# A change to a kernel

A Trainium2 kernel in raw Bass. Each change is traced through the code before it is run; then its result is given, and at the end why.

## The inputs

From the reference program:

~~~python
D_MODEL = 1024
BATCH = 1
SEQ = 256
DEPTH = 2
N_MIXERS = 2
N_DIFF = (DEPTH + 1) // 2
N_RET = DEPTH // 2
DA_HEADS = 8
DA_HEAD_DIM = 64
DA_V_DIM = 2 * DA_HEAD_DIM
Q_BLOCK = 128
RET_HEADS = 4
RET_DK = 256
RET_DV = 512
RET_CHUNK = 128
N_EXPERTS = 64
TOP_K = 8
N_GROUPS = 8
TOPK_GROUPS = 4
EXPERT_FF = 256
SHARED_FF = 256
ROUTED_SCALE = 2.5
DISPATCH_BLOCK = 128
EPS = 1e-6
kernel_name = "hybrid_diffattn_retnet_moe_adaln"
_drawn_inputs = setup_inputs
def setup_inputs(seed: int = 0) -> dict:
    key = jax.random.key(seed)
    ks = jax.random.split(key, 25)
    D, F, SF, E = D_MODEL, EXPERT_FF, SHARED_FF, N_EXPERTS
    nrm = lambda k, shape, s: jax.random.normal(k, shape, jnp.float32) * s
    gain = lambda k, shape: 1.0 + 0.02 * jax.random.normal(k, shape, jnp.float32)
    ret_in = 2 * RET_HEADS * RET_DK + 2 * RET_HEADS * RET_DV
    return {
        "x": nrm(ks[0], (BATCH, SEQ, D), 1.0),
        "c": nrm(ks[1], (BATCH, D), 1.0),
        "norm_mix": gain(ks[2], (DEPTH, D)),
        "norm_ffn": gain(ks[3], (DEPTH, D)),
        "ada_w": nrm(ks[4], (DEPTH, D, 6 * D), 0.5 * D ** -0.5),
        "ada_b": nrm(ks[5], (DEPTH, 6 * D), 0.02),
        "da_w_in": nrm(ks[6], (N_DIFF, D, 6 * DA_HEADS * DA_HEAD_DIM), D ** -0.5),
        "da_w_out": nrm(ks[7], (N_DIFF, DA_HEADS * DA_V_DIM, D), (DA_HEADS * DA_V_DIM) ** -0.5),
        "da_lq1": nrm(ks[8], (N_DIFF, DA_HEAD_DIM), 0.1),
        "da_lk1": nrm(ks[9], (N_DIFF, DA_HEAD_DIM), 0.1),
        "da_lq2": nrm(ks[10], (N_DIFF, DA_HEAD_DIM), 0.1),
        "da_lk2": nrm(ks[11], (N_DIFF, DA_HEAD_DIM), 0.1),
        "da_subln": gain(ks[12], (N_DIFF, DA_V_DIM)),
        "ret_w_in": nrm(ks[13], (N_RET, D, ret_in), D ** -0.5),
        "ret_w_out": nrm(ks[14], (N_RET, RET_HEADS * RET_DV, D), (RET_HEADS * RET_DV) ** -0.5),
        "ret_gn": gain(ks[15], (N_RET, RET_HEADS * RET_DV)),
        "router_w": nrm(ks[16], (DEPTH, D, E), D ** -0.5),
        "router_b": nrm(ks[17], (DEPTH, E), 0.01),
        "exp_w1": nrm(ks[18], (DEPTH, E, D, F), D ** -0.5),
        "exp_w3": nrm(ks[19], (DEPTH, E, D, F), D ** -0.5),
        "exp_w2": nrm(ks[20], (DEPTH, E, F, D), F ** -0.5),
        "sh_w1": nrm(ks[21], (DEPTH, D, SF), D ** -0.5),
        "sh_w3": nrm(ks[22], (DEPTH, D, SF), D ** -0.5),
        "sh_w2": nrm(ks[23], (DEPTH, SF, D), SF ** -0.5),
        "final_norm": gain(ks[24], (D,)),
    }
def setup_inputs(seed=0):
    import zlib
    import numpy as np
    out = dict(_drawn_inputs(seed))
    spreads = {}
    factors = {'da_lk1': 4.382, 'da_lq2': 4.776, 'ret_gn': 6.727, 'final_norm': 2.847}
    for name, (base, spread) in spreads.items():
        noise = np.random.default_rng([zlib.crc32(name.encode()), seed]).standard_normal(out[name].shape)
        drawn = base * np.exp(spread * noise) if base else spread * noise
        out[name] = __import__('jax').numpy.asarray(drawn.astype(out[name].dtype))
    for name, factor in factors.items():
        out[name] = (out[name] * factor).astype(out[name].dtype)
    return out
~~~

## The kernel

This version passes the check below. Parts that the changes do not touch are left out, as marked.

~~~python
import math
from contextlib import ExitStack
import concourse.bass as bass
from concourse import mybir
F32 = mybir.dt.float32
BF16 = mybir.dt.bfloat16
F32R = mybir.dt.float32r
I32 = mybir.dt.int32
ALU = mybir.AluOpType
ACT = mybir.ActivationFunctionType
AX_X = mybir.AxisListType.X
P = 128
EPS = 1e-6
RING = 12
TW = 2048
SLOTS = 64
DA_HEADS, DA_DH = 8, 64
RET_HEADS, RET_DK = 4, 256
GROUPS, TOPG, TOPK = 8, 4, 8
ROUTED_SCALE = 2.5
FAR = 1e30
LATER = [(1, s) for s in range(4)] + [(0, s) for s in range(2, 6)] + [(1, 4), (1, 5)]
AT_PROJ = [2, 5, 8, 11]
AT_ITEM = [1, 3, 6, 9, 12, 15]
def plan_stream():
    later = [[("ada", l, 4 * s + q) for q in range(4)] for l, s in LATER]
    order = [("ada", 0, i) for i in range(8)]
# ... lines 28 to 41 left out
def trunk(nc, x, c, norm_mix, norm_ffn, ada_w, ada_b, da_w_in, da_w_out, da_lq1, da_lk1, da_lq2, da_lk2,
          da_subln, ret_w_in, ret_w_out, ret_gn, router_w, router_b, exp_w1, exp_w3, exp_w2,
          sh_w1, sh_w3, sh_w2, final_norm, out):
    _, T, D = x.shape
    TC, KD = T // P, D // P
    E = router_w.shape[2]
    PAIRS = E // 2
    NH = D // 512
    LAM_INIT = 0.8 - 0.6 * math.exp(-0.3 * 0)
    DEPTH = 2
    DA_ITEMS = 2 * DA_HEADS
    order, MOE0 = plan_stream()
# ... lines 54 to 56 left out
    with ExitStack() as ctx:
        def sb(name, shape, dt=F32):
            return ctx.enter_context(nc.sbuf_tensor(name, shape, dt))
        def sb2(name, width):
            with nc.sbuf_tensor(name + "_r", [P, width], F32R) as as_f32r:
                pass
            return sb(name, [P, width]), as_f32r
        def sem(name):
            return ctx.enter_context(nc.semaphore(name))
        ring, ring_r = zip(*(sb2(f"ring{i}", 2 * TW) for i in range(RING // 2)))
        X = sb("X", [P, TC, D])
# ... lines 68 to 75 left out
        ident = sb("ident", [P, P])
# ... lines 77 to 82 left out
        before = sb("before", [P, GROUPS, GROUPS])
        mod_T = sb("mod_T", [P, DEPTH, 6, KD])
        cT = sb("cT", [P, KD])
        cs = sb("cs", [P, KD])
        cb = sb("cb", [P, KD, 32])
# ... lines 88 to 99 left out
        rs = sb("rs", [P, 16])
        banks = [ctx.enter_context(nc.psum_tensor(f"bank{i}", [P, 512], F32)) for i in range(8)]
        mod_dram = nc.dram_tensor("mod_dram", [DEPTH, 6, D], F32, kind="Internal").ap()
# ... lines 103 to 136 left out
        parts = arena[:, 0:3072].bitcast(BF16).rearrange("p (c r d) -> p c r d", c=TC, r=3)
        xg = arena[:, 8736:9760].rearrange("p (k n) -> p k n", k=KD)
        y = arena_r[:, 3072:5120].rearrange("p (r d) -> p r d", r=2)
        S = arena_r[:, 5120:5376]
# ... lines 141 to 184 left out
        sumsq, meansq, root, h_ready, h_turned, hT_act, hT_dve, hT_rounded, hT_split = (
            sem(n) for n in ("sumsq", "meansq", "root", "h_ready", "h_turned", "hT_act", "hT_dve", "hT_rounded", "hT_split"))
# ... lines 187 to 192 left out
        lam_sums, lam_exp = sem("lam_sums"), sem("lam_exp")
        decay_arg, decay_exp, decay_ready = sem("decay_arg"), sem("decay_exp"), sem("decay_ready")
        out_done, x_new = sem("out_done"), sem("x_new")
        part_hi, rest_ready, part_mid, parts_ready = (sem(n) for n in ("part_hi", "rest_ready", "part_mid", "parts_ready"))
        scoresT_ready, weights_ready = sem("scoresT_ready"), sem("weights_ready")
        logits_done, scores_ready, chosen_ready, ranks_done, route_ready = (
            sem(n) for n in ("logits_done", "scores_ready", "chosen_ready", "ranks_done", "route_ready"))
        sh_up, sh_silu, sh_ready, sh_down = (sem(n) for n in ("sh_up", "sh_silu", "sh_ready", "sh_down"))
        U = [{n: sem(f"{n}{l}") for n in (
            "cols_ready", "onehot_ready", "gathered", "xg_lo", "xg_hi", "S_turned", "w_ready", "up_done", "silu_done",
            "eh_ready", "eh_turned", "ehT_ready", "combined", "S_ready", "down0", "down1", "y_hi", "bank0_read",
            "bank1_read")}
            for l in range(DEPTH)]
        routed_done = sem("routed_done")
        dve_step = sem("dve_step")
        written = sem("written")
        def tile_src(key):
            kind, l, i = key
            if kind == "ada":
                s, q = i // 4, i % 4
                return ada_w[l].rearrange("(p k) n -> p k n", k=KD)[:, :, s * D + q * 256:s * D + q * 256 + 256]
            if kind == "mix_in":
                w = (da_w_in if l == 0 else ret_w_in)[0]
                return w.rearrange("(p k) n -> p k n", k=KD)[:, :, i * 256:(i + 1) * 256]
            if kind == "mix_out":
                w = (da_w_out if l == 0 else ret_w_out)[0]
                return w[i * 256:(i + 1) * 256, :].rearrange("(b p) n -> p b n", p=P)
            w = (sh_w1, sh_w3, sh_w2)[i][l]
            return w.rearrange("(p k) n -> p k n", k=KD) if i < 2 else w.rearrange("(p b) n -> p b n", b=2)
        def slot(n):
            return ring[n % RING // 2][:, (n % 2) * TW:(n % 2 + 1) * TW]
        def slot_r(n):
            return ring_r[n % RING // 2][:, (n % 2) * TW:(n % 2 + 1) * TW]
        def tile_in(n):
            return slot(n).rearrange("p (k n) -> p k n", k=KD)
        def tile_out(n):
            return slot(n).rearrange("p (b n) -> p b n", b=2)
        def arrived(eng, n):
            eng.wait_ge(landed[n % RING], 16 * loads[n])
        split = [("mix_in", 0, i) for i in range(12)] + [("mix_out", 0, i) for i in range(4)] + [("shared", 0, i) for i in range(2)]
        split += [("mix_in", 1, i) for i in range(24)] + [("mix_out", 1, i) for i in range(8)] + [("shared", 1, i) for i in range(2)]
        def parts_of(key):
            kind, l, i = key
            hi, lo = high[kind, l][i % 2], slot_r(where[key])
            if kind == "mix_out":
                return [a.rearrange("p (b n) -> p b n", b=2) for a in (hi, lo)]
            return [a.rearrange("p (k n) -> p k n", k=KD) for a in (hi, lo)]
        block = ctx.enter_context(nc.Block())
        @block.sync
        def _(sp):
            def load(n, src):
                out_rows = order[n][0] == "mix_out" or order[n][0:3:2] == ("shared", 2)
                sp.dma_start(tile_out(n) if out_rows else tile_in(n), src).then_inc(landed[n % RING], 16)
            def load_expert(l, t, e):
                n = MOE0[l] + t
                w = (exp_w1, exp_w3, exp_w1, exp_w3, exp_w2, exp_w2)[t % 6][l][bass.ds(e + (0, 0, 1, 1, 0, 1)[t % 6], 1), :, :]
                if t % 6 < 4:
                    sp.dma_start(tile_in(n), w.rearrange("o (p k) n -> p (o k) n", k=KD)).then_inc(landed[n % RING], 16)
                else:
                    sp.dma_start(tile_out(n), w.rearrange("o (p b) n -> p (o b) n", b=2)).then_inc(landed[n % RING], 16)
            units = [sp.alloc_register(f"sp_units{l}") for l in range(DEPTH)]
            def pair_used(l, t, q):
                if t == 0:
                    sp.reg_add(units[l], units[l], sp.value_load(npass[0:1, bass.ds(q, 1)], min_val=1, max_val=4))
                if t in (0, 4):
                    sp.wait_ge(U[l]["up_done" if t == 0 else "down1"], sp.snap(units[l], min_val=1, max_val=128))
            at = 0
            for l in range(DEPTH):
                for n in range(at, MOE0[l] + RING):
                    m = n - RING
                    if m >= 0 and order[m][0] == "expert":
                        pair_used(l - 1, (n - at) % 6, PAIRS - 2 + (n - at) // 6)
                    if order[n][0] == "pad":
                        continue
                    if m >= 0 and order[m][0] != "expert":
                        sp.wait_ge(tiles_used, sum(order[i][0] != "expert" for i in range(m + 1)))
                    if n < MOE0[l]:
                        load(n, tile_src(order[n]))
                    else:
                        load_expert(l, n - MOE0[l], 2 * ((n - MOE0[l]) // 6))
                sp.wait_ge(route_ready, l + 1)
                sp.reg_mov(units[l], 0)
                with sp.Fori(0, PAIRS // 2 - 1) as it:
                    for t in range(RING):
                        pair_used(l, t % 6, it * 2 + t // 6)
                        load_expert(l, t, it * 4 + 4 + 2 * (t // 6))
                at = MOE0[l] + 3 * E
# ... lines 280 to 282 left out
            def step(ins):
                ins.then_inc(pool_step, 1)
                steps[0] += 1
                pool.wait_ge(pool_step, steps[0])
# ... lines 287 to 313 left out
            def store_rows(l, first, at, count):
                pool.wait_ge(rows_ready, at + count)
                for q in range(4):
                    pool.dma_start(mod_dram[l, first:first + count].rearrange("s (q n) -> q s n", q=4)[q:q + 1],
                                   mrow[32 * q:32 * q + 1, at:at + count, :]).then_inc(rows_stored, 16)
            def spread(l, s, done):
                pool.dma_start(gains[:, s, :], mod_dram[l, s:s + 1, :].broadcast_to([P, D])).then_inc(done, 16)
            def turn_mods(l, first):
                pool.dma_start(mod_T[:, l, first:first + 2, :],
                               mod_dram[l, first:first + 2].rearrange("s (p k) -> p s k", k=KD)
                               ).then_inc(mod_T_in[2 * l + first // 3], 16)
# ... lines 325 to 381 left out
        def _(act):
# ... lines 383 to 389 left out
            def release(k):
                act.sem_inc(tiles_used, k)
            norms = [0]
            def norm_stats():
                n = norms[0]
                for tc in range(TC):
                    if n == 0:
                        act.wait_ge(x_in, 16)
                    else:
                        act.wait_ge(x_new, TC * (n - 1) + tc + 1)
                    nc.scalar.activation(h[:, tc, :], X[:, tc, :], ACT.Square, accum_out=ss[:, tc:tc + 1]
                                         ).then_inc(sumsq, 1)
                act.wait_ge(meansq, n + 1)
                nc.scalar.activation(rs[:, 0:TC], ss[:, 0:TC], ACT.Sqrt).then_inc(root, 1)
                norms[0] += 1
            def evict_hT():
                n = norms[0] - 1
                act.wait_ge(mod_T_in[n], 1 if n == 0 else 16)
                for m in (0, 2):
                    act.wait_ge(h_turned, 4 * n + m + 1)
                    for kk in range(2):
                        k = 2 * m + kk
                        ins = nc.scalar.activation(hT_full[:, k, :], banks[m][:, T * kk:T * kk + T], ACT.Identity,
                                                   scale=mod_T[:, n // 2, 3 * (n % 2) + 1, k:k + 1],
                                                   bias=mod_T[:, n // 2, 3 * (n % 2), k:k + 1])
                    ins.then_inc(hT_act, 1)
                for m in range(4):
                    if m % 2 == 0:
                        act.wait_ge(hT_act, 2 * n + m // 2 + 1)
                    else:
                        act.wait_ge(hT_dve, 2 * n + m // 2 + 1)
                    nc.scalar.copy(hT_hi[:, 2 * m:2 * m + 2, :], hT_full[:, 2 * m:2 * m + 2, :]).then_inc(hT_rounded, 1)
            def round_w(*key):
                if key in split:
                    arrived(act, where[key])
                    nc.scalar.copy(high[key[0:2]][key[2] % 2], slot(where[key])).then_inc(w_hi, 1)
            norm_stats()
            for hd in range(RET_HEADS):
                log_g = math.log1p(-(2.0 ** (-5.0 - hd)))
                act.wait_ge(decay_arg, hd + 1)
                nc.scalar.activation(decay[:, hd, :], decay[:, hd, :], ACT.Exp, scale=log_g).then_inc(decay_exp, 1)
            act.wait_ge(lam_sums, 1)
            nc.scalar.activation(lexp[:, :], lsum[:, :], ACT.Exp).then_inc(lam_exp, 1)
# ... lines 433 to 435 left out
            proj = [0]
            def evict_proj(dst, func=None):
                act.wait_ge(proj_done, proj[0] + 1)
                src = banks[3 + proj[0] % 4][:, :].rearrange("p (m t) -> p m t", m=2)
                if func is None:
                    nc.scalar.copy(dst, src).then_inc(proj_out, 1)
                else:
                    nc.scalar.activation(dst, src, func).then_inc(proj_out, 1)
                proj[0] += 1
                release(1)
            def mixer_out(l, tiles):
                for i in range(tiles):
                    act.wait_ge(out_done, (0 if l == 0 else 4) + i + 1)
                    release(1)
                    round_w("mix_out", l, i + 2)
            def moe(l):
# ... lines 452 to 454 left out
                round_w("shared", l, 1)
                nc.scalar.copy(parts[:, :, 0, :], h).then_inc(part_hi, 1)
                act.wait_ge(logits_done, l + 1)
                nc.scalar.activation(scoreT, banks[2][:, 0:T], ACT.Sigmoid).then_inc(scoresT_ready, 1)
                act.wait_ge(rest_ready, l + 1)
                nc.scalar.copy(parts[:, :, 1, :], h).then_inc(part_mid, 1)
                act.wait_ge(sh_up, l + 1)
                nc.scalar.activation(sg, banks[0][:, :], ACT.Silu).then_inc(sh_silu, 1)
                release(2)
                act.wait_ge(sh_down, l + 1)
                release(MOE0[l] - where["shared", l, 2])
                act.wait_ge(route_ready, l + 1)
                u = U[l]
                unit = act.alloc_register(f"act_unit{l}")
                act.reg_mov(unit, 0)
                with act.Fori(0, PAIRS) as q:
                    n = act.value_load(npass[0:1, bass.ds(q, 1)], min_val=1, max_val=4)
                    with act.Fori(0, n) as i:
                        g = act.snap(unit, min_val=0, max_val=127)
                        act.wait_ge(u["gathered"], g * 2 + 1)
                        for k in range(4):
                            ins = nc.scalar.activation(xg[:, k, :], banks[2][:, P * k:P * k + P], ACT.Identity,
                                                       scale=mod_T[:, l, 4, k:k + 1], bias=mod_T[:, l, 3, k:k + 1])
                        ins.then_inc(u["xg_lo"], 1)
                        act.wait_ge(u["up_done"], g + 1)
                        nc.scalar.activation(sg[:, 0:256], banks[1][:, 0:256], ACT.Silu).then_inc(u["silu_done"], 1)
                        act.wait_ge(u["eh_turned"], g + 1)
                        nc.scalar.copy(ehT, banks[2][:, 0:256].rearrange("p (b n) -> p b n", b=2)).then_inc(u["ehT_ready"], 1)
                        for hf in range(NH):
                            act.wait_ge(u[f"down{hf}"], g + 1)
                            nc.scalar.copy(y[:, 0, 512 * hf:512 * hf + 512], banks[hf][:, :]).then_inc(u["y_hi"], 1)
                        act.reg_add(unit, unit, 1)
            def evict_aT(n):
                act.wait_ge(a_turned, n + 1)
                W = P * (1 + n % 2)
                nc.scalar.copy(da_aT[:, n % 2, 0:1 + n % 2, :], banks[5 + n % 2][:, 0:W].rearrange("p (b q) -> p b q", q=P)
                               ).then_inc(aT_ready, 1)
            def square_o(n):
                act.wait_ge(o_ready, n + 1)
                if n >= 2:
                    act.wait_ge(o_sumsq, n - 1)
                nc.scalar.activation(da_junk[:, n % 2, :], da_o[:, n % 2, n // 2, :], ACT.Square,
                                     accum_out=ss[:, DA_HEADS * (n % 2) + n // 2:DA_HEADS * (n % 2) + n // 2 + 1]
                                     ).then_inc(o_sumsq, 1)
# ... lines 499 to 528 left out
            for n in range(2 * DA_HEADS):
                W = P * (1 + n % 2)
# ... lines 531 to 534 left out
                for m in range(2):
                    nc.scalar.activation(da_s[:, n % 2, m, 0:W], da_s[:, n % 2, m, 0:W], ACT.Exp, scale=0.125,
                                         bias=soft[:, 0, n, m:m + 1], accum_out=soft[:, 1, n, m:m + 1]).then_inc(exp_done, 1)
                if n >= 1:
                    evict_aT(n - 1)
# ... lines 540 to 546 left out
            act.wait_ge(o_meansq, 1)
            nc.scalar.activation(rs[:, :], ss[:, :], ACT.Sqrt).then_inc(o_root, 1)
            round_w("mix_out", 0, 1)
            act.wait_ge(ada_done, 2 + len(LATER))
# ... lines 551 to 582 left out
            act.wait_ge(o_meansq, 2)
            nc.scalar.activation(rs[:, 0:8], ss[:, 0:8], ACT.Sqrt).then_inc(o_root, 1)
            round_w("mix_out", 1, 0)
            for g in range(4):
# ... lines 587 to 592 left out
            norm_stats()
            for tc in range(TC):
                act.wait_ge(h_ready, 2 * 4 + tc + 1)
                act.dma_start(out[0, P * tc:P * (tc + 1), :], h[:, tc, :]).then_inc(written, 16)
            act.wait_ge(written, 16 * TC)
        @block.tensor
        def _(pe):
            def ada(l, s, bank):
                tiles = [where["ada", l, 4 * s + q] for q in range(4)]
                for n in tiles:
                    arrived(pe, n)
                for k in range(KD):
                    for q in range(4):
                        ins = nc.tensor.matmul(bank[32 * q:32 * q + 32, :],
                                               cb[:, k, :], tile_in(tiles[q])[:, k, :], start=(k == 0), stop=(k == KD - 1))
                ins.then_inc(ada_done, 1)
            norms = [0]
            def turn_h():
                pe.wait_ge(h_ready, TC * (norms[0] + 1))
                for m in range(4):
                    for kk in range(2):
                        for tc in range(TC):
                            ins = nc.tensor.transpose(
                                banks[m][:, T * kk + P * tc:T * kk + P * tc + P],
                                h[:, tc, :].rearrange("t (p k) -> t k p", k=KD)[:, 2 * m + kk, :], ident[:, :])
                    ins.then_inc(h_turned, 1)
                norms[0] += 1
            def hT_there():
                pe.wait_ge(hT_split, 4 * norms[0])
            def product(out, a, b, first, last):
                for i, (x1, x2) in enumerate(((0, 0), (0, 1), (1, 0))):
                    ins = nc.tensor.matmul(out, a[x1], b[x2], start=(first and i == 0), stop=(last and i == 2),
                                           skip_group_check=True)
                return ins
            def w_there(*key):
                pe.wait_ge(w_lo, split.index(key) + 1)
            hTs = (hT_hi, hT_lo)
            proj = [0]
            def project(l, i, token_major):
# ... lines 632 to 643 left out
                proj[0] += 1
            def mix_out(l, tiles, src):
                for i in range(tiles):
                    w_there("mix_out", l, i)
                    ws = parts_of(("mix_out", l, i))
                    pe.wait_ge(oT_split, (i + 1 if l == 0 else 4 + i // 2 + 1))
                    for b in range(2):
                        for tc in range(TC):
# ... lines 652 to 657 left out
            def moe(l):
# ... lines 659 to 688 left out
                w = tile_out(where["shared", l, 2])
# ... lines 690 to 697 left out
                def combine(tc, last=False):
                    for hf in range(NH):
                        for r in range(2):
                            ins = nc.tensor.matmul(banks[4 + NH * tc + hf][:, :], S[:, P * tc:P * tc + P],
                                                   y[:, r, 512 * hf:512 * hf + 512], start=False, stop=(last and r == 1),
                                                   skip_group_check=True)
                    return ins
# ... lines 705 to 709 left out
                with pe.Fori(0, PAIRS // 2) as it:
                    for pair in range(2):
# ... lines 712 to 714 left out
                        def arrived_now(t):
                            pe.wait_ge(landed[(t0 + t) % RING], it * 16 + 16 * loads[t0 + t])
                        n = pe.value_load(npass[0:1, bass.ds(it * 2 + pair, 1)], min_val=1, max_val=4)
                        with pe.Fori(0, n):
                            g = pe.snap(unit, min_val=0, max_val=127)
                            pe.wait_ge(u["onehot_ready"], g + 1)
                            for half in range(2):
                                if half == 1:
                                    pe.wait_ge(u["bank0_read"], g + 1)
                                for kk in range(4):
                                    for tc in range(TC):
                                        for r in range(3):
                                            ins = nc.tensor.matmul(
                                                banks[2 - 2 * half][:, P * kk:P * kk + P],
                                                parts[:, tc, r, :].rearrange("t (p k) -> t k p", k=KD)[:, 4 * half + kk, :],
                                                Pg[:, tc, :], start=(tc == 0 and r == 0), stop=(tc == TC - 1 and r == 2))
                                ins.then_inc(u["gathered"], 1)
                            pe.wait_ge(u["S_ready"], g + 1)
                            for tc in range(TC):
                                nc.tensor.matmul(banks[3][:, P * tc:P * tc + P], Pg[:, tc, :], ident16[:, :],
                                                 start=True, stop=True)
                            for tc in range(TC):
                                ins = nc.tensor.matmul(
                                    banks[3][:, T:T + 6], Pg[:, tc, :],
                                    wparts[:, tc].rearrange("p e r -> p (e r)")[:, bass.ds(it * 12 + 6 * pair, 6)],
                                    start=(tc == 0), stop=(tc == TC - 1))
                            ins.then_inc(u["S_turned"], 1)
                            pe.wait_ge(u["bank1_read"], g + 1)
                            for k in range(KD):
                                if k % 4 == 0:
                                    pe.wait_ge(u["xg_lo" if k == 0 else "xg_hi"], g + 1)
                                for j in range(2):
                                    if k == 0:
                                        arrived_now(2 * j)
                                        arrived_now(2 * j + 1)
                                    ins = nc.tensor.matmul(banks[1][SLOTS * j:SLOTS * (j + 1), :],
                                                           xg[:, k, SLOTS * j:SLOTS * (j + 1)], w13[j][:, k, :, :],
                                                           start=(k == 0), stop=(k == KD - 1))
                            ins.then_inc(u["up_done"], 1)
                            combine(0)
                            pe.wait_ge(u["eh_ready"], g + 1)
# ... lines 756 to 760 left out
                            for hf in range(NH):
                                for b in range(2):
                                    for j in range(2):
                                        if hf == 0 and b == 0:
                                            arrived_now(4 + j)
                                        ins = nc.tensor.matmul(banks[hf][SLOTS * j:SLOTS * (j + 1), :],
                                                               ehT[:, b, SLOTS * j:SLOTS * (j + 1)],
                                                               w2[j][:, b, 512 * hf:512 * hf + 512], start=(b == 0), stop=(b == 1))
                                ins.then_inc(u["down0" if hf == 0 else "down1"], 1)
                            pe.reg_add(unit, unit, 1)
                total = pe.snap(unit, min_val=PAIRS, max_val=128)
# ... lines 772 to 788 left out
            def later(k):
                if k >= 2:
                    pe.wait_ge(bank_rows_read, k - 1)
                ada(*LATER[k], banks[7 * (1 - k % 2)][:, 0:256])
# ... lines 793 to 798 left out
            def scores(n):
                hd, qb = n // 2, n % 2
                if n >= 2:
                    pe.wait_ge(s_ready, n - 1)
                for m in range(2):
                    ins = nc.tensor.matmul(banks[1 + 2 * (n % 2) + m][:, 0:P * (1 + qb)],
                                           qT[64 * m:64 * m + 64, hd, P * qb:P * qb + P],
                                           kT[64 * m:64 * m + 64, hd, 0:P * (1 + qb)], start=True, stop=True)
                ins.then_inc(scored, 1)
            def turn_a(n):
                pe.wait_ge(a_ready, n + 1)
                if n >= 2:
                    pe.wait_ge(o_ready, n - 1)
                for kb in range(1 + n % 2):
                    ins = nc.tensor.transpose(banks[5 + n % 2][:, P * kb:P * kb + P], da_a[:, n % 2, P * kb:P * kb + P], ident[:, :])
                ins.then_inc(a_turned, 1)
            def attend(n):
                hd, qb = n // 2, n % 2
                pe.wait_ge(aT_ready, n + 1)
                for kb in range(1 + qb):
                    ins = nc.tensor.matmul(banks[5 + n % 2][:, T:T + P], da_aT[:, n % 2, kb, :], da_v[:, kb, P * hd:P * hd + P],
                                           start=(kb == 0), stop=(kb == qb))
                ins.then_inc(pv_done, 1)
# ... lines 822 to 847 left out
            def ret_scores(hd):
                if hd >= 2:
                    pe.wait_ge(s_ready, DA_ITEMS + hd - 1)
                bank = banks[hd % 2]
                for kk in range(2):
                    nc.tensor.matmul(bank[:, 0:T], kT[:, 2 * hd + kk, 0:P], qT[:, 2 * hd + kk, :], start=(kk == 0), stop=(kk == 1))
                for kk in range(2):
                    ins = nc.tensor.matmul(bank[:, T:T + P], kT[:, 2 * hd + kk, P:T], qT[:, 2 * hd + kk, P:T],
                                           start=(kk == 0), stop=(kk == 1))
                ins.then_inc(scored, 1)
            def ret_attend(hd):
                pe.wait_ge(s_ready, DA_ITEMS + hd + 1)
                v = [ret_v[:, jb, 512 * hd:512 * hd + 512] for jb in range(2)]
                if hd >= 1:
                    pe.wait_ge(o_ready, DA_ITEMS + 2 * hd - 1)
                nc.tensor.matmul(banks[5][:, :], ret_s[:, 0:P], v[0], start=True, stop=True).then_inc(pv_done, 1)
                if hd >= 1:
                    pe.wait_ge(o_ready, DA_ITEMS + 2 * hd)
                nc.tensor.matmul(banks[6][:, :], ret_s[:, P:T], v[0], start=True, stop=False)
                nc.tensor.matmul(banks[6][:, :], ret_s[:, T:T + P], v[1], start=False, stop=True).then_inc(pv_done, 1)
# ... lines 868 to 884 left out
        def _(dve):
            steps = [0]
            def step(ins):
                ins.then_inc(dve_step, 1)
                steps[0] += 1
                dve.wait_ge(dve_step, steps[0])
            dve.wait_ge(c_silu, 1)
            nc.vector.tensor_copy(cb[:, :, :], cs[:, :].unsqueeze(2).to_broadcast([P, KD, 32])).then_inc(cb_ready, 1)
            dve.wait_ge(consts_in, 16 * 5)
            step(nc.vector.tensor_tensor(lprod, lvec[:, 0:4:2, :], lvec[:, 1:4:2, :], ALU.mult))
            nc.vector.tensor_reduce(lsum[:, :], lprod, AX_X, ALU.add).then_inc(lam_sums, 1)
            nc.vector.tensor_scalar(subs[:, :], subg[:, :], 1.0 - LAM_INIT, None, ALU.mult)
            norms = [0]
            def norm_root(last=False):
                n = norms[0]
                dve.wait_ge(sumsq, TC * (n + 1))
                nc.vector.tensor_scalar(ss[:, 0:TC], ss[:, 0:TC], 1.0 / D, EPS, ALU.mult, ALU.add).then_inc(meansq, 1)
                dve.wait_ge(root, n + 1)
                step(nc.vector.reciprocal(rs[:, 0:TC], rs[:, 0:TC]))
                if not last:
                    for tc in range(TC):
                        nc.vector.tensor_scalar(h[:, tc, :], X[:, tc, :], rs[:, tc:tc + 1], None, ALU.mult).then_inc(h_ready, 1)
                norms[0] += 1
            def evict_hT():
                n = norms[0] - 1
                dve.wait_ge(mod_T_in[n], 1 if n == 0 else 16)
                for m in (1, 3):
                    dve.wait_ge(h_turned, 4 * n + m + 1)
                    for kk in range(2):
                        k = 2 * m + kk
                        ins = nc.vector.tensor_scalar(hT_full[:, k, :], banks[m][:, T * kk:T * kk + T],
                                                      mod_T[:, n // 2, 3 * (n % 2) + 1, k:k + 1],
                                                      mod_T[:, n // 2, 3 * (n % 2), k:k + 1], ALU.mult, ALU.add)
                    ins.then_inc(hT_dve, 1)
                for m in range(4):
                    dve.wait_ge(hT_rounded, 4 * n + m + 1)
                    nc.vector.tensor_tensor(hT_lo[:, 2 * m:2 * m + 2, :], hT_full[:, 2 * m:2 * m + 2, :],
                                            hT_hi[:, 2 * m:2 * m + 2, :], ALU.subtract).then_inc(hT_split, 1)
            def low_part(*key):
                dve.wait_ge(w_hi, split.index(key) + 1)
                nc.vector.tensor_tensor(slot_r(where[key]), slot(where[key]),
                                        high[key[0:2]][key[2] % 2], ALU.subtract).then_inc(w_lo, 1)
            def update_x(gate, done, at):
                for tc in range(TC):
                    dve.wait_ge(done, at[tc])
                    for hf in range(NH):
                        ins = nc.vector.tensor_tensor(h[:, tc, 512 * hf:512 * hf + 512], banks[4 + NH * tc + hf][:, :],
                                                      gains[:, gate, 512 * hf:512 * hf + 512], ALU.mult)
                    step(ins)
                    ins = nc.vector.tensor_tensor(X[:, tc, :], X[:, tc, :], h[:, tc, :], ALU.add).then_inc(x_new, 1)
            def moe(l):
                norm_root()
# ... lines 937 to 939 left out
                dve.wait_ge(part_hi, l + 1)
                nc.vector.tensor_tensor(h, h, parts[:, :, 0, :], ALU.subtract).then_inc(rest_ready, 1)
                low_part("shared", l, 1)
                dve.wait_ge(scores_ready, l + 1)
# ... lines 944 to 982 left out
                nc.vector.tensor_tensor(shT, sg.rearrange("p (b t) -> p b t", b=2),
                                        banks[1][:, :].rearrange("p (b t) -> p b t", b=2), ALU.mult).then_inc(sh_ready, 1)
                dve.wait_ge(ranks_done, l + 1)
                nc.vector.scalar_tensor_tensor(out=choice, in0=banks[3][:, 0:TC * E].rearrange("p (c e) -> p c e", c=TC),
# ... lines 987 to 995 left out
                dve.wait_ge(part_mid, l + 1)
                nc.vector.tensor_tensor(parts[:, :, 2, :], h, parts[:, :, 1, :], ALU.subtract).then_inc(parts_ready, 1)
                step(nc.vector.tensor_copy(wparts[:, :, :, 0], weight))
                step(nc.vector.tensor_tensor(wrest, weight, wparts[:, :, :, 0], ALU.subtract))
                step(nc.vector.tensor_copy(wparts[:, :, :, 1], wrest))
                nc.vector.memset(S.bitcast(F32), 0.0).then_inc(u["S_ready"], 1)
                nc.vector.memset(w_slot, 0.0).then_inc(u["S_turned"], 1)
                nc.vector.memset(marks, 0.0).then_inc(u["bank1_read"], 1)
                nc.vector.tensor_tensor(wparts[:, :, :, 2], wrest, wparts[:, :, :, 1], ALU.subtract).then_inc(weights_ready, 1)
                dve.wait_ge(route_ready, l + 1)
                unit = dve.alloc_register(f"dve_unit{l}")
                dve.reg_mov(unit, 0)
                with dve.Fori(0, PAIRS) as q:
                    n = dve.value_load(npass[0:1, bass.ds(q, 1)], min_val=1, max_val=4)
                    with dve.Fori(0, n):
                        g = dve.snap(unit, min_val=0, max_val=127)
                        dve.wait_ge(u["gathered"], g * 2 + 2)
                        for k in range(4, KD):
                            ins = nc.vector.tensor_scalar(xg[:, k, :], banks[0][:, P * (k - 4):P * (k - 4) + P],
                                                          mod_T[:, l, 4, k:k + 1], mod_T[:, l, 3, k:k + 1], ALU.mult, ALU.add)
                        ins.then_inc(u["xg_hi"], 1)
                        dve.wait_ge(u["S_turned"], g + 2)
                        for j in range(2):
                            nc.vector.tensor_reduce(w_slot[SLOTS * j:SLOTS * (j + 1), :],
                                                    banks[3][SLOTS * j:SLOTS * (j + 1), T + 3 * j:T + 3 * j + 3], AX_X, ALU.add
                                                    ).then_inc(u["w_ready"], 1)
                        dve.wait_ge(u["w_ready"], g * 2 + 2)
                        dve.wait_ge(u["silu_done"], g + 1)
                        nc.vector.scalar_tensor_tensor(out=eh.rearrange("p b n -> p n b"),
                                                       in0=banks[1][:, 256:512].rearrange("p (n b) -> p n b", b=2),
                                                       scalar=w_slot, in1=sg[:, 0:256].rearrange("p (n b) -> p n b", b=2),
                                                       op0=ALU.mult, op1=ALU.mult).then_inc(u["eh_ready"], 1)
                        dve.wait_ge(u["combined"], g + 1)
                        nc.vector.tensor_copy(S, banks[3][:, 0:T]).then_inc(u["S_ready"], 1)
# ... lines 1030 to 1044 left out
            nc.vector.scalar_tensor_tensor(out=mrow0[:, 1, :], in0=mrow0[:, 1, :], scalar=1.0, in1=nrow0[:, 0, :],
                                           op0=ALU.add, op1=ALU.mult).then_inc(row0_ready, 1)
            nc.vector.tensor_tensor(mrow0[:, 0, :], banks[4][:, 0:256], brow0[:, 0, :], ALU.add).then_inc(row0_ready, 1)
            dve.wait_ge(rows0_turned, 1)
            nc.vector.tensor_copy(mod_T[:, 0, 0:2, :], banks[5][:, 0:2 * KD].rearrange("p (s k) -> p s k", s=2)
                                  ).then_inc(mod_T_in[0], 1)
            evict_hT()
            def later_rows(k):
# ... lines 1053 to 1062 left out
                if sec % 3 == 1:
                    gain = nrowA[:, 0, :] if l == 0 else nrowB[:, sec // 3, :]
                    nc.vector.scalar_tensor_tensor(out=mrow[:, k, :], in0=mrow[:, k, :], scalar=1.0, in1=gain,
                                                   op0=ALU.add, op1=ALU.mult).then_inc(rows_ready, 1)
                else:
                    dve.sem_inc(rows_ready, 1)
# ... lines 1069 to 1073 left out
            def finish_a(n):
                W = P * (1 + n % 2)
                dve.wait_ge(exp_done, 2 * n + 2)
                step(nc.vector.reciprocal(soft[:, 2, n, :], soft[:, 1, n, :]))
                step(nc.vector.tensor_tensor(soft[:, 2, n, 1:2], soft[:, 2, n, 1:2], nlam[:, :], ALU.mult))
                if n >= 2:
                    dve.wait_ge(a_turned, n - 1)
                step(nc.vector.tensor_scalar(da_a[:, n % 2, 0:W], da_s[:, n % 2, 0, 0:W], soft[:, 2, n, 0:1], None, ALU.mult))
                nc.vector.scalar_tensor_tensor(out=da_a[:, n % 2, 0:W], in0=da_s[:, n % 2, 1, 0:W], scalar=soft[:, 2, n, 1:2],
                                               in1=da_a[:, n % 2, 0:W], op0=ALU.mult, op1=ALU.add).then_inc(a_ready, 1)
            def keep_o(n):
                dve.wait_ge(pv_done, n + 1)
                nc.vector.tensor_copy(da_o[:, n % 2, n // 2, :], banks[5 + n % 2][:, T:T + P]).then_inc(o_ready, 1)
            for n in range(DA_ITEMS):
                hd, qb = n // 2, n % 2
                W = P * (1 + qb)
# ... lines 1090 to 1098 left out
                step(nc.vector.tensor_reduce(soft[:, 0, n, :], sn, AX_X, ALU.max))
                nc.vector.tensor_scalar(soft[:, 0, n, :], soft[:, 0, n, :], -0.125, None, ALU.mult).then_inc(s_ready, 1)
                if n >= 3:
                    keep_o(n - 3)
# ... lines 1103 to 1110 left out
            dve.wait_ge(o_sumsq, DA_ITEMS)
            nc.vector.tensor_scalar(ss[:, :], ss[:, :], 1.0 / P, EPS, ALU.mult, ALU.add).then_inc(o_meansq, 1)
            dve.wait_ge(o_root, 1)
            step(nc.vector.reciprocal(rs[:, :], rs[:, :]))
# ... lines 1115 to 1175 left out
_INS = ["x", "c", "norm_mix", "norm_ffn", "ada_w", "ada_b", "da_w_in", "da_w_out", "da_lq1", "da_lk1", "da_lq2",
        "da_lk2", "da_subln", "ret_w_in", "ret_w_out", "ret_gn", "router_w", "router_b", "exp_w1", "exp_w3",
        "exp_w2", "sh_w1", "sh_w3", "sh_w2", "final_norm"]
_OUTS = [((1, 256, 1024), "float32")]
def kernel(**inputs):
# ... lines 1181 to 1186 left out
    for name in _INS:
        a = _np.ascontiguousarray(inputs[name])
        arrays[f"in_{name}_dram"] = a
        args.append(nc.dram_tensor(f"in_{name}_dram", a.shape, _mybir.dt.from_np(a.dtype), kind="ExternalInput").ap())
    for i, (shape, dtype) in enumerate(_OUTS):
        dt = _mybir.dt.from_np(_np.dtype(dtype))
        args.append(nc.dram_tensor(f"out_{i}_dram", shape, dt, kind="ExternalOutput").ap())
# ... lines 1194 to 1198 left out
~~~

## The check

Each version is built for the chip and then run in the instruction-level simulator with its race detector on. The run must end, and the outputs must be finite and agree with the reference within bounds. A version can fail by a data race, a semaphore race, a deadlock, NaN or inf, wrong values, a read of memory that it has not written, or a refusal by the build. The simulator fills memory that was never written with NaN and refuses most reads of bytes that still belong to an earlier tile.

## Change 1, to the kernel above

~~~diff
--- before.py
+++ after.py
@@ -199,7 +199,7 @@
             sem(n) for n in ("logits_done", "scores_ready", "chosen_ready", "ranks_done", "route_ready"))
         sh_up, sh_silu, sh_ready, sh_down = (sem(n) for n in ("sh_up", "sh_silu", "sh_ready", "sh_down"))
         U = [{n: sem(f"{n}{l}") for n in (
-            "cols_ready", "onehot_ready", "gathered", "xg_lo", "xg_hi", "S_turned", "w_ready", "up_done", "silu_done",
+            "cols_ready", "onehot_ready", "gathered", "xg_act", "xg_dve", "S_turned", "w_ready", "up_done", "silu_done",
             "eh_ready", "eh_turned", "ehT_ready", "combined", "S_ready", "down0", "down1", "y_hi", "bank0_read",
             "bank1_read")}
             for l in range(DEPTH)]
@@ -210,7 +210,7 @@
             kind, l, i = key
             if kind == "ada":
                 s, q = i // 4, i % 4
-                return ada_w[l].rearrange("(p k) n -> p k n", k=KD)[:, :, s * D + q * 256:s * D + q * 256 + 256]
+                return ada_w[l].rearrange("(p k) n -> p k n", k=KD)[:, 2 * q:2 * q + 2, s * D:(s + 1) * D]
             if kind == "mix_in":
                 w = (da_w_in if l == 0 else ret_w_in)[0]
                 return w.rearrange("(p k) n -> p k n", k=KD)[:, :, i * 256:(i + 1) * 256]
@@ -241,7 +241,7 @@
         @block.sync
         def _(sp):
             def load(n, src):
-                out_rows = order[n][0] == "mix_out" or order[n][0:3:2] == ("shared", 2)
+                out_rows = order[n][0] in ("mix_out", "ada") or order[n][0:3:2] == ("shared", 2)
                 sp.dma_start(tile_out(n) if out_rows else tile_in(n), src).then_inc(landed[n % RING], 16)
             def load_expert(l, t, e):
                 n = MOE0[l] + t
@@ -471,11 +471,12 @@
                     n = act.value_load(npass[0:1, bass.ds(q, 1)], min_val=1, max_val=4)
                     with act.Fori(0, n) as i:
                         g = act.snap(unit, min_val=0, max_val=127)
-                        act.wait_ge(u["gathered"], g * 2 + 1)
-                        for k in range(4):
-                            ins = nc.scalar.activation(xg[:, k, :], banks[2][:, P * k:P * k + P], ACT.Identity,
-                                                       scale=mod_T[:, l, 4, k:k + 1], bias=mod_T[:, l, 3, k:k + 1])
-                        ins.then_inc(u["xg_lo"], 1)
+                        for half in range(2):
+                            act.wait_ge(u["gathered"], g * 2 + half + 1)
+                            for k in (4 * half, 4 * half + 1):
+                                ins = nc.scalar.activation(xg[:, k, :], banks[2 - 2 * half][:, P * (k % 4):P * (k % 4) + P], ACT.Identity,
+                                                           scale=mod_T[:, l, 4, k:k + 1], bias=mod_T[:, l, 3, k:k + 1])
+                            ins.then_inc(u["xg_act"], 1)
                         act.wait_ge(u["up_done"], g + 1)
                         nc.scalar.activation(sg[:, 0:256], banks[1][:, 0:256], ACT.Silu).then_inc(u["silu_done"], 1)
                         act.wait_ge(u["eh_turned"], g + 1)
@@ -599,12 +600,13 @@
         def _(pe):
             def ada(l, s, bank):
                 tiles = [where["ada", l, 4 * s + q] for q in range(4)]
-                for n in tiles:
-                    arrived(pe, n)
                 for k in range(KD):
+                    if k % 2 == 0:
+                        arrived(pe, tiles[k // 2])
                     for q in range(4):
                         ins = nc.tensor.matmul(bank[32 * q:32 * q + 32, :],
-                                               cb[:, k, :], tile_in(tiles[q])[:, k, :], start=(k == 0), stop=(k == KD - 1))
+                                               cb[:, k, :], tile_out(tiles[k // 2])[:, k % 2, 256 * q:256 * q + 256],
+                                               start=(k == 0), stop=(k == KD - 1))
                 ins.then_inc(ada_done, 1)
             norms = [0]
             def turn_h():
@@ -614,7 +616,7 @@
                         for tc in range(TC):
                             ins = nc.tensor.transpose(
                                 banks[m][:, T * kk + P * tc:T * kk + P * tc + P],
-                                h[:, tc, :].rearrange("t (p k) -> t k p", k=KD)[:, 2 * m + kk, :], ident[:, :])
+                                h[:, tc, P * (2 * m + kk):P * (2 * m + kk + 1)], ident[:, :])
                     ins.then_inc(h_turned, 1)
                 norms[0] += 1
             def hT_there():
@@ -726,7 +728,7 @@
                                         for r in range(3):
                                             ins = nc.tensor.matmul(
                                                 banks[2 - 2 * half][:, P * kk:P * kk + P],
-                                                parts[:, tc, r, :].rearrange("t (p k) -> t k p", k=KD)[:, 4 * half + kk, :],
+                                                parts[:, tc, r, P * (4 * half + kk):P * (4 * half + kk + 1)],
                                                 Pg[:, tc, :], start=(tc == 0 and r == 0), stop=(tc == TC - 1 and r == 2))
                                 ins.then_inc(u["gathered"], 1)
                             pe.wait_ge(u["S_ready"], g + 1)
@@ -741,8 +743,8 @@
                             ins.then_inc(u["S_turned"], 1)
                             pe.wait_ge(u["bank1_read"], g + 1)
                             for k in range(KD):
-                                if k % 4 == 0:
-                                    pe.wait_ge(u["xg_lo" if k == 0 else "xg_hi"], g + 1)
+                                if k % 2 == 0:
+                                    pe.wait_ge(u["xg_act" if k % 4 == 0 else "xg_dve"], g * 2 + k // 4 + 1)
                                 for j in range(2):
                                     if k == 0:
                                         arrived_now(2 * j)
@@ -903,7 +905,9 @@
                 step(nc.vector.reciprocal(rs[:, 0:TC], rs[:, 0:TC]))
                 if not last:
                     for tc in range(TC):
-                        nc.vector.tensor_scalar(h[:, tc, :], X[:, tc, :], rs[:, tc:tc + 1], None, ALU.mult).then_inc(h_ready, 1)
+                        nc.vector.tensor_scalar(h[:, tc, :].rearrange("t (k p) -> t k p", k=KD),
+                                                X[:, tc, :].rearrange("t (p k) -> t k p", k=KD), rs[:, tc:tc + 1], None, ALU.mult
+                                                ).then_inc(h_ready, 1)
                 norms[0] += 1
             def evict_hT():
                 n = norms[0] - 1
@@ -1009,11 +1013,12 @@
                     n = dve.value_load(npass[0:1, bass.ds(q, 1)], min_val=1, max_val=4)
                     with dve.Fori(0, n):
                         g = dve.snap(unit, min_val=0, max_val=127)
-                        dve.wait_ge(u["gathered"], g * 2 + 2)
-                        for k in range(4, KD):
-                            ins = nc.vector.tensor_scalar(xg[:, k, :], banks[0][:, P * (k - 4):P * (k - 4) + P],
-                                                          mod_T[:, l, 4, k:k + 1], mod_T[:, l, 3, k:k + 1], ALU.mult, ALU.add)
-                        ins.then_inc(u["xg_hi"], 1)
+                        for half in range(2):
+                            dve.wait_ge(u["gathered"], g * 2 + half + 1)
+                            for k in (4 * half + 2, 4 * half + 3):
+                                ins = nc.vector.tensor_scalar(xg[:, k, :], banks[2 - 2 * half][:, P * (k % 4):P * (k % 4) + P],
+                                                              mod_T[:, l, 4, k:k + 1], mod_T[:, l, 3, k:k + 1], ALU.mult, ALU.add)
+                            ins.then_inc(u["xg_dve"], 1)
                         dve.wait_ge(u["S_turned"], g + 2)
                         for j in range(2):
                             nc.vector.tensor_reduce(w_slot[SLOTS * j:SLOTS * (j + 1), :],
~~~

### Trace

1. Hunks in order.
 - U names: `xg_lo`/`xg_hi` become `xg_act`/`xg_dve`.
 - `tile_src` "ada": a tile is now two k-rows by 1024 columns, not eight by 256.
 - `load`: ada tiles land through `tile_out`.
 - ACT unit loop: k = 0,1 from `banks[2]`, then 4,5 from `banks[0]`; one `xg_act` per half.
 - PE `ada`: waits spread over k; operand from `tile_out`.
 - `turn_h`: contiguous block of `h`.
 - PE gather: contiguous block of `parts`.
 - PE up-projection: waits at every even k.
 - `norm_root`: writes `h` k-major.
 - DVE unit loop: k = 2,3 from `banks[2]`, then 6,7 from `banks[0]`; one `xg_dve` per half.

2. Ada tiles: do source and destination shapes agree? For q=1 the source is `[:, 2:4, s*D:(s+1)*D]`, shape [128, 2, 1024]. `tile_out` views the 2048-wide slot as [128, 2, 1024]. They agree, and both versions fill all 2048 words of a partition. The slice ends for q=3 at k=8 = KD, in bounds.

3. Ada matmuls: does each k and column group find its bytes?
 - k=0 waits for `tiles[0]` and reads row 0, columns 0:256, 256:512, 512:768, 768:1024 for q=0..3. k=3 uses `tiles[1]`, row 1. k=7 uses `tiles[3]`, row 1, after the wait made at k=6.
 - Row `32*q` of the bank still receives section columns 256q:256q+256, as `store_rows` expects from `mrow[32 * q:32 * q + 1, ...]`. Each q is its own 32-partition quadrant, so the four open groups do not clear each other's bits (the Trainium skill's PSUM page gives the zero region as bank × written quadrants).
 - `ins.then_inc(ada_done, 1)` is on the last matmul. The tensor engine page states that MATMULs complete in program order, so the release of all four tiles behind `ada_done` still follows their reads. All four waits are met by loads already queued; spreading them introduces no cycle.

4. `h` layout: does every printed reader follow the permutation?
 - Writer: out `(k p)`, in `(p k)`, so `h[t, 128k+p] = X[t, 8p+k]*rs`. The shapes are both [128, 8, 128]; the source steps 8 elements along the free dimension, which is legal for a VectorE SBUF operand, and the pointer scalar is unchanged.
 - `turn_h` for m=3, kk=1 reads columns 896:1024, which is k=7; the old view selected elements 8p+7. Same data.
 - `parts[:, :, 0, :]` copies `h`, the subtraction `h - parts` is elementwise, and parts 1 and 2 keep the same order. The gather at half=1, kk=0 reads 512:640, hence k=4, matching `mod_T[..., 4]`.
 - `norm_stats` and `update_x` use `h` only as natural-order scratch, and the last norm skips the changed write (`if not last`). The printed readers agree. `moe` is partly left out on PE and DVE, so unseen readers of `h` there are not judged.

5. Counts of the new semaphores. For unit g, ACT increments `xg_act` twice and DVE `xg_dve` twice. PE waits `g * 2 + k // 4 + 1`:
 - g=0: k=0 `xg_act`≥1, k=2 `xg_dve`≥1, k=4 `xg_act`≥2, k=6 `xg_dve`≥2.
 - g=5: 11, 11, 12, 12.
 - g=127: 255, 255, 256, 256.
 Each count equals what has been produced at that half. The increment rides on the second of two instructions of a FIFO engine, so both k are covered. No printed use of the old names survives.

6. Can the unit loop deadlock? PE issues half 0, waits `bank0_read`, issues half 1, then S work, then the `xg` waits. ACT and DVE at half 1 wait for `gathered` ≥ 2g+2, which PE increments without needing either `xg` semaphore. `bank0_read` comes from the previous unit, with its first value among left-out lines. No cycle appears.

7. Are xg bytes overwritten too early? ACT's write of `xg[:, 0]` for g+1 follows `gathered` ≥ 2g+3, which a PE matmul issued after unit g's up-projection increments. MATMULs complete in order, so the old reads are over. ACT and DVE write disjoint k blocks.

8. Bank use while xg is made: which engines touch `banks[2]` at half 0? Before, ACT read only `banks[2]`, after `gathered` ≥ 2g+1, and DVE read only `banks[0]`, after 2g+2. Now for g=0:
 - ACT waits `gathered` ≥ 1 and reads `banks[2]` columns 0:128 and 128:256.
 - DVE waits `gathered` ≥ 1 and reads `banks[2]` columns 256:384 and 384:512.
 The same increment frees both. All 128 partitions of one 2 KiB bank are read by two engines, and no semaphore runs from ACT to DVE or back between the reads: `xg_act` and `xg_dve` are waited on only by PE.

9. Do disjoint columns or pure reads save it? The Trainium skill's PSUM page says a bank × quadrant collides across ScalarE and VectorE even when both only read, and at different columns, and that colliding readers mostly get wrong data. At half 1 the pair recurs on `banks[0]` after `gathered` ≥ 2. Might an earlier wait stagger them? At g=0 both stand behind `route_ready` and the same `gathered` value; at later g, ACT's last y copy and DVE's tail differ in time but both precede the next half-0 gather finishing, or may do so. Nothing orders them.

10. Other places in the passing code show the separation the change drops: `evict_hT` gives ACT banks 0, 2 and DVE banks 1, 3; for `banks[1]` DVE waits `silu_done` before reading the upper half. PE against these banks stays ordered: later writes to bank 2 (turned eh) follow `eh_ready`, after PE has passed both `xg` waits, and `down0` on bank 0 comes later still.

11. Weighing. Layout, counts, shapes and buffer reuse close. The remaining fault is the unordered ACT and DVE reading of `banks[2]`, then `banks[0]`, in every unit from layer 0's first pass. No written byte is contested, so values would hold if only overlapping writes were checked; that is the main doubt. As a PSUM bank conflict it is met first, and the forecast is a reported race.

Verdict before the run: it fails with a data race (chance of passing: 37 in 100).

### Result

The version failed with a data race.

~~~text
PsumBankConflict: PSUM bank conflict (core 0): Activation READ(bank2) and the earlier DVE READ(bank2) both use PSUM bank 2, partitions 0-31, and nothing orders them: the earlier instruction is DVE instruction #279 and engine Activation is only synchronized with DVE instructions through #277.
Prior Instruction I-5914 : DVE TensorScalarPtr out=[dt.float32@arena_set+9120:[[12288, 128], [1, 128]]] in=[dt.float32@bank2_set+384:[[512, 128], [1, 128]], dt.float32@mod_T_set+35:[[96, 128], [1, 1]], dt.float32@mod_T_set+27:[[96, 128], [1, 1]]] op0=AluOpType.mult reverse0=False op1=AluOpType.add reverse1=False apply_transpose=False is_tensor_scalar_addr=False is_scalar_tensor_tensor=False is_tensor_tensor_scan=False negate_second_output=False  update:S[xg_dve0]++1
Current Instruction I-1094 : ACT Activation wait:S[gathered0]>=R[Activation_tmp_1091] out=[dt.float32@arena_set+8736:[[12288, 128], [1, 128]]] in=[dt.float32@bank2_set:[[512, 128], [1, 128]], dt.float32@mod_T_set+24:[[96, 128], [1, 1]], dt.float32@mod_T_set+32:[[96, 128], [1, 1]], 0] func=ActivationFunctionType.Identity 
~~~

## Trying a fix

Steps 8 and 9 found it: the message pairs DVE #279, k=3 at bank2+384, with the Activation of k=0 at bank2, known only through #277. DVE must wait for `xg_act` of the same half, which also closes `banks[0]` and keeps both splits.

~~~diff
--- before.py
+++ after.py
@@ -1015,5 +1015,5 @@
                         g = dve.snap(unit, min_val=0, max_val=127)
                         for half in range(2):
-                            dve.wait_ge(u["gathered"], g * 2 + half + 1)
+                            dve.wait_ge(u["xg_act"], g * 2 + half + 1)
                             for k in (4 * half + 2, 4 * half + 3):
                                 ins = nc.vector.tensor_scalar(xg[:, k, :], banks[2 - 2 * half][:, P * (k % 4):P * (k % 4) + P],
~~~

ACT raises `xg_act` to 2g+half+1 after its two reads, themselves behind `gathered`, so DVE's reads follow both the gather and ACT. The next unit's ACT reads follow a gather that PE issues after `xg_dve` reaches 2g+2. ACT never waits for this half's DVE reads, so no cycle arises. The remaining risk is a wrong value hidden so far: a left-out reader of the permuted `h`, or of an ada tile. That seems unlikely. Chance of passing: 87 in 100.

The patched version passed the check.

The run confirms that waiting on `xg_act` orders the two readers of `banks[2]` and of `banks[0]`; the patched version was not run on a chip. It cures the fault and keeps both splits, giving up the overlap of ACT and DVE within a half. With DVE back on `gathered`, ACT could wait on `xg_dve` instead; that version was not run.

"ACT never waits for this half's DVE reads" holds only up to ACT's `up_done` wait, since PE passes `xg_dve` first. ACT raises `xg_act` for both halves before that wait, so there is still no cycle.

## Why change 1 failed

The rule comes from the message and agrees with the Trainium skill's PSUM page: ScalarE and VectorE conflict on one bank and quadrant, even for two reads at different columns. Before the change, `banks[2]` went wholly to ACT and `banks[0]` wholly to DVE in these reads.

A chip would meet the fault where the two reads overlap in time: the PSUM page reports `PSUM_COLLISION` and mostly wrong data for colliding readers. This kernel on a chip: not run.

The trace in hindsight. The forecast before the first run was right, by the right cause; steps 8 and 9 decided it. The run stopped at the pair on `banks[2]`, so the half-1 pair on `banks[0]` was not reached.

Step 11's doubt, whether only contested writes are checked, is settled: the message objects to two reads. The patched version keeps the ada tiles and the permuted `h`, so its pass bears out the values that steps 2 to 4 expect, and the `h` readers of `moe` that step 4 left unjudged raised no fault in the simulator. Step 6 left the first value of `bank0_read` to lines not shown.

To carry over. When a change lets two of TensorE, ScalarE and VectorE use one PSUM bank, look for semaphore waits that order the two accesses, directly or through another engine; different columns and pure reads do not separate them within a quadrant.
